# Transformer layer: causal biased attention, pooling branch, gated merge, convolutional feed-forward

A Trainium2 kernel in Tile, and a series of changes to it. Each change is traced through the code, then its result is given.

The kernel splits fp32 operands into `hi` and `lo` parts, and `mm3` forms a product of split operands with three PE matmuls; `seven` computes several large projections from seven half-size products. All matmul results go through eight one-bank `ps` slots, from which ScalarE and VectorE copy them to SBUF. In attention, `scores` runs two heads on separate 64-partition row halves, `maxima` adds the bias strips, `softmax` follows on ScalarE and `normalize` on VectorE and GpSimd, `trans` transposes the probabilities and `pv` applies them to the values. Data dependences are ordered by generated semaphores, while `tc.keep_in_program_order` and `tc.issue_after` shape the issue order on an engine. Pools opened after a `close()` reuse the SBUF that the closed pool held.

## The inputs

The reference program's inputs, by name, type and shape:

~~~text
x: float32 [1, 512, 1024]
w_in: float32 [1, 1024, 4096]
rel_bias: float32 [8, 32]
w_pool_group: float32 [1, 4, 128, 128]
pool_scale: float32 [1, 512]
w_branch_attn: float32 [1, 512, 1024]
w_branch_pool: float32 [1, 512, 1024]
w_out: float32 [1, 1024, 1024]
ln1_g: float32 [1, 1024]
ln1_b: float32 [1, 1024]
w_ffn_in: float32 [1, 1024, 5632]
conv_w: float32 [1, 3, 2816]
conv_b: float32 [1, 2816]
w_ffn_out: float32 [1, 2816, 1024]
ln2_g: float32 [1, 1024]
ln2_b: float32 [1, 1024]
~~~

## The kernel

This version passes the check below. Parts that the changes do not touch are left out, as marked.

~~~python
import math
from contextlib import ExitStack
import concourse.bass as bass
import concourse.tile as tile
from concourse import mybir
from concourse._compat import with_exitstack
F32 = mybir.dt.float32
F32R = mybir.dt.float32r
AF = mybir.ActivationFunctionType
ALU = mybir.AluOpType
PSUM = bass.MemoryType.PSUM
P = 128
S = 512
D = 1024
KT = D // P
NT = S // P
H = 8
DH = 64
DFF = 2816
NF = DFF // P
POOL_WINDOWS = (2, 4, 8, 16)
N_BUCKETS = 32
MAX_DISTANCE = 128
ALPHA = 2.0 ** 0.25
EPS = 1e-5
NEG = -1e30
STRIP = 640
PAD = 16
LEAD = 3
RING = 5
SLOT = D + 64
BESIDE = 2
TMP = 7
PLAIN = (3, 2)
WARM = 7
RAW = 1
KH = NF // 2
TAIL = 8
GSEVEN = 1
BRANCH = (("z", 0), ("z", 1), ("z", 2), ("br", 6), ("o", 0), ("o", 1), ("o", 2), ("br", 7))
SEVEN = tuple(range(2, 19))
COVER = 4
AHEAD = {"A": 4, "X": 5, "D": 6}
EARLY = {("i", 1, "X"): 3, ("i", 1, "D"): 2, ("i", 2, "A"): 3, ("i", 2, "X"): 2, ("i", 2, "D"): 3}
SUMMED = (("i", 1),)
PRODUCTS = ("T3", "B11", "B21", "T1", "T2", "B22", "T4")
@with_exitstack
def layer_kernel(ctx: ExitStack, tc: tile.TileContext, xT, x, w_v, w_c, rel_bias, invcnt, w_group,
                 pscale, w_br, w_out, lnr, w_fi, convp, w_fo, out):
    nc = tc.nc
    const = ctx.enter_context(tc.tile_pool(name="const", bufs=1))
    wp = ctx.enter_context(tc.tile_pool(name="wp", bufs=1))
    edge = ctx.enter_context(tc.tile_pool(name="edge", bufs=1, side="right"))
    edge.tile([P, 8], F32, name="edge_t")
    actp = ExitStack()
    act = actp.enter_context(tc.tile_pool(name="act", bufs=1, side="right"))
    ps = ctx.enter_context(tc.tile_pool(name="ps", bufs=8, space=PSUM))
    dram = ctx.enter_context(tc.tile_pool(name="dram", bufs=1, space=bass.MemoryType.DRAM))
    def bank(name):
        return ps.tile([P, S], F32, tag="ps", name=name)
    def flip(v):
        (pst, pn), (_, n) = v.ap
        return bass.AP(tensor=v.tensor, offset=v.offset + P - 1, ap=[[pst, pn], [P, n // P], [-1, P]])
    def split(hi, lo, src, copy=None):
        if copy:
            copy(hi, src)
        else:
            state["hi"] = nc.scalar.activation(hi, src, AF.Copy)
        state["lo"] = nc.vector.tensor_tensor(lo, src, hi.bitcast(F32), op=ALU.subtract)
        return state["lo"]
# ... lines 71 to 75 left out
    def add(key, *tiles):
        at[key] = len(chunks)
        chunks.extend(tiles)
    def add_seven(key, *two):
        pair_of[key] = two
        for q in "AXDY":
            add((*key, q), (key, q))
# ... lines 83 to 107 left out
    def slot(i, n, near=False):
        o = BESIDE if near else 0
        return tuple(wp.tile([P, SLOT], F32R, tag=f"w{q}", name=f"w{q}{i}", bufs=RING)[:, o:o + n]
                     for q in ("hi", "lo"))
    state = {"next": 0, "limit": WO0 - 1}
    def fetch(pool=None, early=None):
# ... lines 114 to 135 left out
        raw = wp.tile([P, D], F32, tag="wraw", name=f"wraw{i}", bufs=3)
        if pool is None:
            hi, lo = slot(i, D, FI0 <= i < FI0 + COVER)
        else:
            hi = pool.tile([P, D], F32R, name=f"whi{i}")
            lo = pool.tile([P, D], F32R, name=f"wlo{i}")
# ... lines 142 to 153 left out
    def araw(f):
        return wp.tile([P, D], F32, tag="wraw", name=f"araw{f}", bufs=3)
# ... lines 156 to 175 left out
    def fetch_seven(i, key, q):
# ... lines 177 to 194 left out
        return hi, lo
    def half(name, sl):
        return w_fo[int(name[1]) - 1, 2 - int(name[2])][:, sl]
    def piece(c):
        return slice(c * D, min((c + 1) * D, KH * S))
    def fetch_fo(i, name, c):
        sl = piece(c)
        n = sl.stop - sl.start
        step = {"T3": "=B11", "B11": "+B12", "T1": "+B22", "T2": "+B21", "T4": None}
        if name in step:
            raw = tw[:, sl]
        else:
            raw = wp.tile([P, D], F32, tag="wraw", name=f"wraw{i}", bufs=3)[:, :n]
            nc.sync.dma_start(raw, half(name, sl))
        hi, lo = slot(i, n)
        split(hi, lo, raw)
        then = step.get(name)
        if then and then[0] == "+":
            nc.gpsimd.dma_start(raw, half(then[1:], sl), accum_op=ALU.add)
        elif then:
            nc.sync.dma_start(raw, half(then[1:], sl))
        return hi, lo
    def weights(i):
        while state["next"] <= min(i + LEAD, state["limit"]):
            fetch()
        return ready[i]
    def mm3(out_, w, a, start, stop, pin=False, **kw):
        (wh, wl), (ah, al) = w, a
        ins = nc.tensor.matmul(out_, wh, ah, start=start, stop=False, **kw)
        if pin:
            tc.keep_in_program_order(ins)
        nc.tensor.matmul(out_, wh, al, start=False, stop=False, **kw)
        state["mm"] = nc.tensor.matmul(out_, wl, ah, start=False, stop=stop, **kw)
    def split3(v, a):
        return tuple(t.rearrange("p (a c) -> p a c", a=a) for t in v)
    t1, t2 = slice(0, 256), slice(256, 512)
    k1, k2 = slice(0, 4), slice(4, 8)
    parts = ("nT1", "T3", "nT2", "T4")
    def flush():
        if pending:
            pending.pop()()
    def t_form(n, tt, b11, b12, b21, b22, cut=True, c=slice(0, 256)):
        if n in ("nT1", "T3"):
            v, a = {"nT1": (b11, b11), "T3": (b12, b22)}[n]
            nc.vector.tensor_tensor(v, a, b12, op=ALU.subtract)
        else:
            v, a = {"nT2": (b22, b11), "T4": (b21, b22)}[n]
            nc.vector.scalar_tensor_tensor(v, a, -1.0, v, op0=ALU.mult, op1=ALU.subtract)
        if cut:
            split(*(t[:, :, c] for t in tt[n]), v)
        return v
    def s_mm(key, q, part, act_, b, start, pin=False):
        wh, wl = split3(weights(at[(*key, q)]), 4 if q == "D" else KT)
        for k in range(4):
            mm3(b, (wh[:, 4 * part + k, :], wl[:, 4 * part + k, :]), (act_[0][:, k, :], act_[1][:, k, :]),
                start and k == 0, k == 3, pin and k == 0, skip_group_check=not start)
    def seven_a(key, whole, y):
        ba, bc = (bank(f"s{q}{key[0]}{key[1]}") for q in "ac")
        s_mm(key, "A", 0, (whole[0][:, k1, t1], whole[1][:, k1, t1]), ba[:, 256:], True)
        nc.scalar.activation(y, ba[:, 256:], AF.Copy)
        s_mm(key, "A", 1, (whole[0][:, k2, t1], whole[1][:, k2, t1]), bc[:, :256], True)
        return ba, bc
    def seven(key, whole, tt, y, u, done, between=None, begun=None):
        ba, bc = begun or seven_a(key, whole, y)
        bb = bank(f"sb{key[0]}{key[1]}")
        chain, low, c11 = ba[:, 256:], bb[:, :256], bc[:, :256]
        def b_(k, t):
            return whole[0][:, k, t], whole[1][:, k, t]
        flush()
        s_mm(key, "X", 0, tt["T3"], low, True)
        state["low"] = nc.scalar.activation(u[:, t2], low, AF.Copy)
        s_mm(key, "Y", 0, tt["nT2"], chain, False)
        nc.scalar.activation(u[:, t1], chain, AF.Copy)
        s_mm(key, "D", 0, tt["T4"], low, False)
        nc.vector.tensor_tensor(u[:, t1], u[:, t1], low, op=ALU.add)
        if between:
            between()
        s_mm(key, "X", 1, tt["nT1"], chain, False, between)
        nc.vector.tensor_tensor(u[:, t2], u[:, t2], chain, op=ALU.add)
        state["add"] = nc.vector.tensor_tensor(ba[:, t1], y, c11, op=ALU.add)
        def close():
            s_mm(key, "Y", 1, b_(k2, t2), chain, False, between)
            done(ba, u)
        pending.append(close)
    xT_hi = act.tile([P, KT, S], F32R, tag="actT_hi", name="xT_hi")
    xT_lo = act.tile([P, KT, S], F32R, tag="actT_lo", name="xT_lo")
    keepp = ExitStack()
    keepz = keepp.enter_context(tc.tile_pool(name="keepz", bufs=1, reuse_waits="tile"))
    zT = keepz.tile([P, 4, S], F32, tag="zT", name="zT")
    quad = ExitStack()
    gq = quad.enter_context(tc.tile_pool(name="gq", bufs=1, side="right", reuse_waits="tile"))
    qraw = [gq.tile([P, D], F32, name=f"quad{n}") for n in range(4)]
    quads = [t.rearrange("p (k t) -> p k t", k=4) for t in qraw]
    gX, gD = gq.tile([P, D], F32, name="gX"), gq.tile([P, S], F32, name="gD")
    attn = ExitStack()
    av = attn.enter_context(tc.tile_pool(name="av", bufs=3, side="right", reuse_waits="tile"))
    strips = {}
    pooling = ExitStack()
    pb = pooling.enter_context(tc.tile_pool(name="pb", bufs=1, side="right", reuse_waits="tile"))
    wg = pb.tile([P, 4, P], F32, name="wg")
    phase = ExitStack()
    pw = phase.enter_context(tc.tile_pool(name="pw", bufs=1, reuse_waits="tile"))
    ti = {n: tuple(pw.tile([P, 4, 256], F32R, name=f"i{n}_{q}") for q in ("hi", "lo")) for n in parts}
    xr = [pw.tile([P, 4, S], F32, name=f"xr{n}") for n in range(2)]
    eps_t = const.tile([P, 1], F32, name="eps_t")
    nc.gpsimd.memset(eps_t, EPS)
    dummy = const.tile([P, 1], F32, name="dummy")
    nc.scalar.activation(dummy, eps_t, AF.Copy)
    wb_ = bank("warm_ps")
    for i in range(WARM):
        nc.tensor.matmul(wb_, *(nc.const_aps.tensor(1.0, [P, n], mybir.dt.bfloat16) for n in (P, S)),
                         start=True, stop=True)
    def load_x(kt, xk, c=slice(0, S), copy=None):
        state["x"] = nc.sync.dma_start(xk[:, c], xT[kt * P:(kt + 1) * P, c])
        state["xlo"] = split(xT_hi[:, kt, c], xT_lo[:, kt, c], xk[:, c], copy)
    for kt in range(KT):
        xk = xr[kt // 4][:, kt % 4, :]
        if kt == 0:
            load_x(kt, xk, slice(0, 256), nc.vector.tensor_copy)
            fetch(early=lambda: load_x(kt, xk, slice(256, 512), nc.vector.tensor_copy))
        else:
            load_x(kt, xk)
            if kt % 2 == 0:
                fetch()
    behind = ExitStack()
    behind.enter_context(tc.issue_after(state["x"].ins))
    rel = const.tile([H, N_BUCKETS], F32, name="rel")
    nc.sync.dma_start(rel, rel_bias)
    cinv = const.tile([P, PAD], F32, name="cinv")
    nc.sync.dma_start(cinv, bass.AP(tensor=invcnt.tensor, offset=invcnt.offset, ap=[[0, P], [1, PAD]]))
    psc = const.tile([P, 4], F32, name="psc")
    nc.sync.dma_start(psc, pscale)
    cvp = const.tile([P, NF, 4], F32, name="cvp")
    nc.sync.dma_start(cvp, convp)
    ident = const.tile([P, P], F32, name="ident")
    nc.gpsimd.memset(ident, 1.0)
    nc.gpsimd.affine_select(ident, ident, pattern=[[-1, P]], base=0, channel_multiplier=1,
                            compare_op=ALU.is_equal, fill=0.0)
    nc.sync.dma_start(wg, w_group)
    behind.close()
    F_d = dram.tile([H, STRIP], F32, name="F_d")
    def load_strip(h):
        strips[h] = av.tile([P, S], F32, tag="strip", name=f"strip{h}", bufs=4)
        nc.gpsimd.dma_start(strips[h], bass.AP(tensor=F_d.tensor, offset=F_d.offset + h * STRIP,
                                               ap=[[1, P], [1, S]]))
    def make_table():
        F_sb = av.tile([P, S], F32, tag="strip", name="F_sb", bufs=4)
# ... lines 342 to 355 left out
    def write_table(F_sb):
        nc.gpsimd.dma_start(F_d[:, :S], F_sb[:H, :])
    def write_end():
        neg = av.tile([P, S], F32, tag="strip", name="neg", bufs=4)
        nc.vector.memset(neg[:H, :STRIP - S], NEG)
        state["neg"] = nc.sync.dma_start(F_d[:, S:], neg[:H, :STRIP - S])
    state["limit"] = 3
    vv = av.tile([P, NT, H * DH], F32, name="vv", bufs=1)
# ... lines 364 to 385 left out
    QK = {}
    def split_heads(p, *behind):
        qh, ql, kh, kl = QK[p] = [av.tile([P, S], F32R, tag=t, name=f"{t}_{p}", bufs=1)
                                  for t in ("qh", "ql", "kh", "kl")]
        with ExitStack() as held:
            for ins in behind:
                held.enter_context(tc.issue_after(ins.ins))
            for hi, lo, raw, scale in ((kh, kl, raw_k[p], -1.0), (flip(qh), flip(ql), raw_q[p], DH ** -0.5)):
                nc.scalar.activation(hi, raw, AF.Copy, scale=scale)
                nc.vector.scalar_tensor_tensor(lo, raw, scale, hi.bitcast(F32), op0=ALU.mult, op1=ALU.subtract)
    sums = {}
    def pool_sum(j, b, sign=1.0, eng=None):
        eng = eng or nc.gpsimd
        w = POOL_WINDOWS[j]
        pt = pb.tile([P, PAD + S], F32, tag="tmp", name=f"pt{j}", bufs=TMP)
        nc.gpsimd.memset(pt[:, :PAD], 0.0)
        state["pt"] = nc.scalar.activation(pt[:, PAD:], b, AF.Copy, scale=sign)
        cur, sh = pt, 1
        while sh < w:
            nxt = pb.tile([P, PAD + S], F32, tag="tmp", name=f"pw{j}_{sh}", bufs=TMP)
            o = 2 * sh - 1
            state["sum"] = eng.tensor_tensor(nxt[:, o:], cur[:, o:], cur[:, o - sh:PAD + S - sh], op=ALU.add)
            cur, sh = nxt, 2 * sh
        sums[j] = pt, cur
    def pool_dif(j, *behind):
        w = POOL_WINDOWS[j]
        pt, cur = sums.pop(j)
        with ExitStack() as held:
            for ins in behind:
                held.enter_context(tc.issue_after(ins.ins))
            d, x_ = cur[:, PAD:], pt[:, PAD:]
            nc.vector.tensor_tensor(d[:, :w - 1], d[:, :w - 1], cinv[:, :w - 1], op=ALU.mult)
            nc.vector.scalar_tensor_tensor(d[:, w - 1:], d[:, w - 1:], 1.0 / w, x_[:, w - 1:], op0=ALU.mult,
                                           op1=ALU.subtract)
            nc.vector.tensor_tensor(d[:, :w - 1], d[:, :w - 1], x_[:, :w - 1], op=ALU.subtract)
            dif[j] = d
    def pool_out(j):
        b = bank(f"zb{j}")
        nc.tensor.matmul(b, wg[:, j, :], dif[j], start=True, stop=True)
        nc.scalar.activation(zT[:, j, :], b, AF.Copy, scale=psc[:, j:j + 1])
    def in_tile(kind, j):
        wh, wl = split3(weights(at[kind, j]), KT)
        b = bank(f"{kind}{j}")
        for kt in range(KT):
            mm3(b, (wh[:, kt, :], wl[:, kt, :]), (xT_hi[:, kt, :], xT_lo[:, kt, :]), kt == 0, kt == KT - 1)
        if kind == "p":
            return b
        else:
            gslot[j] = gates[:, len(gslot), :]
            nc.scalar.activation(gslot[j], b, AF.Copy)
    blocks = [xr[k][:, :, t] for k in range(2) for t in (t1, t2)]
    with tc.issue_after(state["xlo"].ins):
        formed = [t_form(parts[0], ti, *blocks, cut=False)]
    formed += [t_form(n, ti, *blocks, cut=False) for n in parts[1:3]]
    for n in range(2):
        split(*ti[parts[n]], formed[n])
    state["limit"] = at["i", 0, "A"]
    with tc.issue_after(state["lo"].ins), tc.issue_after(state["hi"].ins):
        fetch()
    formed.append(t_form(parts[3], ti, *blocks, cut=False))
    for n in range(2, 4):
        split(*ti[parts[n]], formed[n])
    with tc.issue_after(state["lo"].ins), tc.issue_after(state["hi"].ins):
        while state["next"] <= state["limit"]:
            fetch()
        table = make_table()
        write_end()
    homes["i", "X"] = lambda n: xr[0][:, n % 2 * 2:n % 2 * 2 + 2, :].rearrange("p a c -> p (a c)")
    homes["i", "D"] = lambda n: xr[1][:, n % 2, :]
    raw_q = {}
    raw_k = {}
    pool_sum(PLAIN[0], in_tile("p", PLAIN[0]), eng=nc.vector)
    state["limit"] = WO0 - 1
    behind_sum = ExitStack()
    behind_sum.enter_context(tc.issue_after(state["sum"].ins))
    behind_sum.enter_context(tc.issue_after(state["pt"].ins))
    second = in_tile("p", PLAIN[1])
    def heads_done(p, ba):
        raw_q[p] = qraw[p][:, :S]
        state["copy"] = nc.scalar.activation(raw_q[p], ba, AF.Copy)
    Ps = {}
    nms = {}
    exps = {}
    PTs = {}
    copies = {}
    offs = [0, P, 3 * P, 6 * P]
    def scores(p, between=None):
        two = (2 * p, 2 * p + 1)
        dst = {}
        for h in two:
            if h + 2 < H:
                load_strip(h + 2)
            b01 = bank(f"sc{h}_01")
            dst[h] = [b01[:, :2 * P], b01[:, 2 * P:], bank(f"sc{h}_2")[:, :3 * P], bank(f"sc{h}_3")]
        qh, ql, kh, kl = QK[p]
        for i in range(NT):
            if between and i == NT - 1:
                between()
            n = max(2, i + 1) * P
            q = slice(i * P, (i + 1) * P)
            for m, (a, b) in enumerate(((ql, kh), (qh, kl), (qh, kh))):
                for e, h in enumerate(two):
                    own = slice(e * DH, (e + 1) * DH)
                    with ExitStack() as held:
                        if between and not (e or m or i):
                            held.enter_context(tc.issue_after(state["mm"].ins))
                        ins = nc.tensor.matmul(dst[h][i], a[own, q], b[own, :n], start=m == 0, stop=m == 2)
                    if e or m or i:
                        tc.keep_in_program_order(ins)
        for h in two:
            maxima(h, dst[h], state["add"] if between else None)
    def maxima(h, dst, behind):
        pp = aw.tile([P, 10 * P], F32, tag="pp", name=f"pp{h}")
        nm = aw.tile([P, NT], F32, tag="nm", name=f"nm{h}")
        rs = aw.tile([P, NT], F32, tag="rs", name=f"rs{h}")
        for i in range(NT):
            n = (i + 1) * P
            with ExitStack() as held:
                if behind and i == 2:
                    held.enter_context(tc.issue_after(behind.ins))
                nc.vector.tensor_tensor_reduce(out=pp[:, offs[i]:offs[i] + n], in0=dst[i][:, :n],
                                               in1=strips[h][:, S - n:], scale=1.0, scalar=-3.0e38,
                                               op0=ALU.add, op1=ALU.max, accum_out=nm[:, i:i + 1])
        nms[h] = nc.vector.tensor_scalar(nm, nm, -1.0, None, op0=ALU.mult)
        Ps[h] = pp, nm, rs
    def softmax(h):
        pp, nm, rs = Ps[h]
        for i in range(NT):
            n = (i + 1) * P
            exps[h] = nc.scalar.activation(pp[:, offs[i]:offs[i] + n], pp[:, offs[i]:offs[i] + n], AF.Exp,
                                           bias=nm[:, i:i + 1], accum_out=rs[:, i:i + 1])
    def normalize(h):
        pp, nm, rs = Ps[h]
        with ExitStack() as held:
            if h > 1:
                held.enter_context(tc.issue_after(copies[(h & ~1) - 2][1].ins))
            nc.vector.reciprocal(rs, rs)
        for i in range(NT):
            n = (i + 1) * P
            state["norm"] = nc.gpsimd.tensor_scalar(pp[:, offs[i]:offs[i] + n], pp[:, offs[i]:offs[i] + n], rs[:, i:i + 1], 1.0,
                                    op0=ALU.mult, op1=ALU.mult)
    begun = {}
    def own(n):
        return xr[1][:, 2, n % 2 * 256:n % 2 * 256 + 256]
    def begin(n):
        begun[n] = seven_a(("i", n), (xT_hi, xT_lo), own(n))
        flush()
    for n in range(1 + pairs):
        if n == 0:
            u, done = xr[1][:, 3, :], lambda ba, u: pool_sum(0, ba)
        else:
            u = raw_k[n - 1] = qraw[n - 1][:, S:]
            done = lambda ba, u, p=n - 1: heads_done(p, ba)
        seven(("i", n), (xT_hi, xT_lo), ti, own(n), u, done, begun=begun.get(n))
        if n == 0:
            behind_sum.close()
            pool_dif(PLAIN[0], state["Y"])
            pool_sum(PLAIN[1], second)
            with tc.issue_after(state["acc"].ins):
                write_table(table)
        elif n == 1:
            pool_out(PLAIN[0])
            pool_dif(PLAIN[1], state["add"])
            pool_dif(0, state["add"])
            pool_sum(1, xr[1][:, 3, :], -1.0)
            add1 = state["add"]
        elif n == 2:
            pool_out(PLAIN[1])
            pool_dif(1, add1)
            with tc.issue_after(state["acc"].ins):
                load_strip(0)
                load_strip(1)
            split_heads(0, state["add"], state["copy"])
        elif n == 3:
            pool_out(0)
            pool_out(1)
            pooling.close()
            aw = attn.enter_context(tc.tile_pool(name="aw", bufs=4, side="right", reuse_waits="tile"))
            scores(0, lambda: begin(pairs))
            split_heads(1)
    phase.close()
    keep = keepp.enter_context(tc.tile_pool(name="keep", bufs=1, reuse_waits="tile"))
    gates = keep.tile([P, H, S], F32, name="gates")
    oT_lo = keep.tile([P, 4, S], F32R, name="oT_lo")
    zT_hi = keep.tile([P, 4, S], F32R, name="zT_hi")
    zT_lo = keep.tile([P, 4, S], F32R, name="zT_lo")
    ap = attn.enter_context(tc.tile_pool(name="ap", bufs=2, reuse_waits="tile"))
    toff = {0: 0, 1: S, 3: S + 3 * P, 2: 2 * S}
    def trans(h):
        pp = Ps[h][0]
        PT = ap.tile([P, 10 * P], F32, tag="PT", name=f"PT{h}")
        bk = [bank(f"tr{h}_{n}") for n in range(3)]
        for kb in (0, 1, 3, 2):
            o = toff[kb]
            for i in range(kb, NT):
                c = o + (i - kb) * P
                nc.tensor.transpose(bk[c // S][:, c % S:c % S + P], pp[:, offs[i] + kb * P:offs[i] + (kb + 1) * P],
                                    ident)
        one = nc.scalar.activation(PT[:, :S], flip(bk[0]), AF.Copy)
        with ExitStack() as held:
            if h + 2 < H:
                held.enter_context(tc.issue_after(nms[h + 2].ins))
            nc.vector.tensor_copy(PT[:, S:2 * S], flip(bk[1]))
            copies[h] = one, nc.vector.tensor_copy(PT[:, 2 * S:], flip(bk[2][:, :2 * P]))
        PTs[h] = PT
    def pv(p, behind=False):
        b = bank(f"ob{p}")
        late_first = (2, 3, 1, 0)
        for kb in late_first:
            n = (NT - kb) * P
            for e in (1, 0):
                h = 2 * p + e
                state["pv"] = nc.tensor.matmul(b[e * DH:(e + 1) * DH, kb * P:], vv[:, kb, h * DH:(h + 1) * DH],
                                 PTs[h][:, toff[kb]:toff[kb] + n], start=kb == late_first[0],
                                 stop=kb == late_first[-1], skip_group_check=True)
                if behind:
                    tc.keep_in_program_order(state["pv"])
        split(oT_hi[:, p, :], oT_lo[:, p, :], b)
        state["o"] = state["hi"], state["lo"]
    branch = {}
    def br_mm(f, br, b=None, ks=range(4), pin=False):
        key, o = (("br", f), 4 * br) if f >= 6 else (("oz"[br], f // 2), f % 2 * 4)
        wh, wl = split3(weights(at[key]), KT)
        b = b or bank(f"br{f}_{br}")
        for k in ks:
            src = (zT_hi[:, k, :], zT_lo[:, k, :]) if br else (oT_hi[:, k, :], oT_lo[:, k, :])
            mm3(b, (wh[:, o + k, :], wl[:, o + k, :]), src, k == 0, k == 3, pin and k == ks[0])
        return b
    def early_fetch(h, limit):
        state["limit"] = limit
        n = min(h + 3 - h % 2, H - 1)
        with ExitStack() as held:
            for ins in (nms[n], exps[n], *copies.get(h, copies.get(h - 1, ()))):
                held.enter_context(tc.issue_after(ins.ins))
            weights(limit)
    def early_branch(f):
        t = branch[f, 1] = gates[:, 2 * GSEVEN + f, :]
        nc.vector.tensor_copy(t, br_mm(f, 1))
    with tc.issue_after(state["low"].ins):
        softmax(0)
    normalize(0)
    with tc.issue_after(exps[0].ins):
        flush()
    softmax(1)
    normalize(1)
    for h in range(H):
        pair, late = divmod(h, 2)
        if not late and h + 2 < H:
            scores(pair + 1)
            if h:
                pv(pair - 1, True)
            if h + 4 < H:
                split_heads(pair + 2, nms[h + 3])
            for n in range(2):
                softmax(h + 2 + n)
        if fill:
            state["limit"] = at["z", 0]
            in_tile(*fill.pop(0))
        elif h < H - 1:
            early_fetch(h, at["z", 0] + h // 2)
            early_branch(h - 2 * GSEVEN)
        with ExitStack() as held:
            if h and not late:
                if h + 2 >= H:
                    pv(pair - 1)
                held.enter_context(tc.issue_after(state["pv"].ins))
            trans(h)
        if not late and h + 2 < H:
            for n in range(2):
                normalize(h + 2 + n)
        if h in (3, 5):
            i = h // 2 - 1
            tc.keep_in_program_order(nc.sync.dma_start(
                out[i * P:(i + 1) * P, :], bass.AP(tensor=lnr.tensor, offset=lnr.offset + 3 * D, ap=[[0, P], [1, D]])))
        if h == 0:
            with tc.issue_after(nms[2].ins), tc.issue_after(exps[0].ins):
                for k in range(4):
                    split(zT_hi[:, k, :], zT_lo[:, k, :], zT[:, k, :])
            oT_hi = keepz.tile([P, 4, S], F32R, tag="zT", name="oT_hi")
        if h == 5:
            with tc.issue_after(state["norm"].ins):
                for n, (k, t) in enumerate(((k1, t1), (k1, t2), (k2, t1), (k2, t2))):
                    nc.gpsimd.dma_start(quads[n], xT[k.start * P:k.stop * P, t].rearrange("(k p) t -> p k t", p=P))
                homes["g", "X"], homes["g", "D"] = lambda f: gX, lambda f: gD
                for q in "XD":
                    coming[q].remove(("g", GSEVEN))
# ... lines 672 to 677 left out
    pv(H // 2 - 1)
    attn.close()
    bra = ExitStack()
    bp = bra.enter_context(tc.tile_pool(name="bp", bufs=1, reuse_waits="tile"))
    more = bp.tile([P, 7, S], F32, name="more")
    product = bp.tile([P, S], F32, name="product")
    second = bp.tile([P, D], F32, name="second")
    homes["g", "X"] = lambda f: second
    coming["X"].remove(("g", GSEVEN + 1))
    fetch_raw(("g", GSEVEN + 1), "X")
    homes.pop(("g", "X"))
    gx = quad.enter_context(tc.tile_pool(name="gx", bufs=1, reuse_waits="tile"))
    tg = {"nT1": tuple(gx.tile([P, 4, 256], F32R, name=f"gnT1_{q}") for q in ("hi", "lo"))}
    gx.tile([P, 256], F32, name="gx_gap")
    for n in parts[1:]:
        tg[n] = tuple(gx.tile([P, 4, 256], F32R, name=f"g{n}_{q}") for q in ("hi", "lo"))
    state["limit"] = at["o", 2]
    with tc.issue_after(copies[H - 1][0].ins), tc.issue_after(copies[H - 1][1].ins):
        weights(state["limit"])
    state["limit"] = WO0 - 1
    mts = {}
    def merged(f, a, b):
        nc.gpsimd.tensor_tensor(a, b, a, op=ALU.add)
        mts[f] = a
    unused = [more[:, n, :] for n in range(7)]
    forms = list(parts)
    order = [(6, 1), (6, 0)] + [(f, 0) for f in range(6)]
    for n, (f, br) in enumerate(order):
# ... lines 706 to 726 left out
    def gate_done(f, ba, u):
        if f < KT - 1:
            for br, v, scale in ((0, ba, 1.0), (1, u, -1.0)):
                nc.scalar.activation(v, v, AF.Sigmoid, scale=scale)
                nc.vector.tensor_tensor(branch[f, br], branch[f, br], v, op=ALU.mult)
            merged(f, branch[f, 0], branch[f, 1])
            unused.append(branch[f, 1])
        else:
            for br, v, scale in ((0, ba, 1.0), (1, u, -1.0)):
                gslot[8 * br + f] = unused.pop(0)
                nc.scalar.activation(gslot[8 * br + f], v, AF.Sigmoid, scale=scale)
    last_bank = []
    def first_half():
        last_bank.append(br_mm(KT - 1, 1, None, range(2), True))
# ... lines 741 to 749 left out
    ext = actp.enter_context(tc.tile_pool(name="ext", bufs=1, side="right"))
    mx_hi = act.tile([P, KT, S], F32R, tag="actT_hi", name="mx_hi")
    mx_lo = act.tile([P, KT, S], F32R, tag="actT_lo", name="mx_lo")
# ... lines 753 to 760 left out
    hw = ctx.enter_context(tc.tile_pool(name="hw", bufs=1, reuse_waits="tile"))
    xs = hw.tile([P, NT, D], F32, name="xs")
    for i in range(NT):
        nc.gpsimd.dma_start(xs[:, i, :], x[i * P:(i + 1) * P, :])
    def ln_rows(r):
        t = hw.tile([P, 2, D], F32, tag="lnb", name=f"lnb{r}")
        nc.gpsimd.dma_start(t, bass.AP(tensor=lnr.tensor, offset=lnr.offset + r * D, ap=[[0, P], [D, 2], [1, D]]))
        nc.gpsimd.tensor_scalar(t[:, 0, :], t[:, 0, :], -0.5, None, op0=ALU.mult)
        return t
    lnb = ln_rows(0)
    ypool = ctx.enter_context(tc.tile_pool(name="ypool", bufs=1, reuse_waits="tile"))
    ytiles = [ypool.tile([P, S], F32, name=f"y{j}") for j in range(2)]
    hp = ExitStack()
    hTp = hp.enter_context(tc.tile_pool(name="hTp", bufs=1, reuse_waits="tile"))
    hT_hi = hTp.tile([P, KT, S], F32R, name="hT_hi")
    hT_lo = hTp.tile([P, KT, S], F32R, name="hT_lo")
    hr = ExitStack()
    hraw = hr.enter_context(tc.tile_pool(name="hr", bufs=1, reuse_waits="tile")).tile([P, KT, S], F32, name="hraw")
    st = const.tile([P, NT, 4, 6], F32, name="st")
    mv = const.tile([P, NT, 2], F32, name="mv")
    rstd = const.tile([P, NT, 2], F32, name="rstd")
    def add_residual(i, c0, c1, b):
        sl = xs[:, i, c0:c1]
        nc.vector.scalar_tensor_tensor(sl, sl, ALPHA, b, op0=ALU.mult, op1=ALU.add)
        for q in range(c0 // 256, c1 // 256):
            nc.vector.bn_stats(st[:, i, q, :], xs[:, i, q * 256:(q + 1) * 256])
    def moments(i):
        mu, var = mv[:, i, 0:1], mv[:, i, 1:2]
        nc.vector.bn_aggr(mv[:, i, :], st[:, i].rearrange("p a b -> p (a b)"))
        nc.scalar.activation(rstd[:, i, 0:1], var, AF.Sqrt, bias=eps_t)
        shifted = st[:, i, 0, 0:1]
        nc.vector.tensor_scalar(shifted, var, EPS, None, op0=ALU.add)
        return mu, shifted
    def invert(i, var, pin=lambda ins: ins):
        r, t = rstd[:, i, 0:1], rstd[:, i, 1:2]
        pin(nc.vector.reciprocal(r, r))
        pin(nc.vector.scalar_tensor_tensor(t, r, var, r, op0=ALU.mult, op1=ALU.mult))
        pin(nc.vector.scalar_tensor_tensor(t, t, 3.0, r, op0=ALU.subtract, op1=ALU.mult))
        return t
    def centre(i, c, mu, src=None):
        return nc.vector.scalar_tensor_tensor(xs[:, i, c], xs[:, i, c] if src is None else src, mu, lnb[:, 0, c],
                                              op0=ALU.subtract, op1=ALU.mult)
    def rescale(i, c, r):
        return nc.vector.scalar_tensor_tensor(xs[:, i, c], xs[:, i, c], r, lnb[:, 1, c], op0=ALU.mult, op1=ALU.add)
    left, right, most, rest = (slice(a, b) for a, b in ((0, 512), (512, D), (512, 768), (768, D)))
    def scale_out(i):
        mu, var = moments(i)
        centre(i, slice(0, D), mu)
        r = invert(i, var)
        nc.scalar.activation(xs[:, i, :], xs[:, i, :], AF.Copy, scale=r)
        nc.gpsimd.dma_start(out[i * P:(i + 1) * P, :], xs[:, i, :], accum_op=ALU.add)
    def share_out(i):
        mu, var = moments(i)
        centre(i, slice(0, D), mu)
        r = invert(i, var)
        nc.scalar.activation(xs[:, i, right], xs[:, i, right], AF.Copy, scale=r)
        rescale(i, left, r)
        nc.gpsimd.tensor_tensor(xs[:, i, right], xs[:, i, right], lnb[:, 1, right], op=ALU.add)
# ... lines 819 to 831 left out
    def ln1_vec(i, wb):
        for n in range(2):
            add_residual(i, n * 512, (n + 1) * 512, wb[n])
        mu, var = moments(i)
        for c in (left, right):
            centre(i, c, mu)
        r = invert(i, var)
        for c in (left, right):
            state["ln"] = rescale(i, c, r)
    def ln1_T(i):
        for n in range(2):
            b = bank(f"ht{i}_{n}")
            for k in range(4):
                kt = 4 * n + k
                nc.tensor.transpose(b[:, k * P:(k + 1) * P], xs[:, i, kt * P:(kt + 1) * P], ident)
            b = b.rearrange("p (a c) -> p a c", a=4)
            split(hT_hi[:, 4 * n:4 * n + 4, i * P:(i + 1) * P], hT_lo[:, 4 * n:4 * n + 4, i * P:(i + 1) * P], b)
            nc.scalar.activation(hraw[:, 4 * n:4 * n + 4, i * P:(i + 1) * P], b, AF.Copy)
    def wo_mm(wb, i, k):
        wh, wl = ready[WO0 + k]
        t = slice(i * P, (i + 1) * P)
        for n in range(2):
            c = slice(n * 512, (n + 1) * 512)
            mm3(wb[n], (mx_hi[:, k, t], mx_lo[:, k, t]), (wh[:, c], wl[:, c]), k == 0, k == KT - 1)
# ... lines 856 to 876 left out
    def fi_mm(j, b, t):
        wh, wl = split3(weights(at["f", j // 2, "au"[j % 2]]), KT)
        for kt in range(KT):
            mm3(b[:, t], (wh[:, kt, :], wl[:, kt, :]), (hT_hi[:, kt, t], hT_lo[:, kt, t]), kt == 0, kt == KT - 1)
    def gated(j, a, u, sign=None):
        y = ytiles[j % 2]
        nc.scalar.activation(y, a, AF.Identity, bias=cvp[:, j, 3:4], scale=cvp[:, j, 2:3])
        nc.vector.scalar_tensor_tensor(y[:, 1:], a[:, :S - 1], cvp[:, j, 1:2], y[:, 1:], op0=ALU.mult, op1=ALU.add)
        nc.vector.scalar_tensor_tensor(y[:, 2:], a[:, :S - 2], cvp[:, j, 0:1], y[:, 2:], op0=ALU.mult, op1=ALU.add)
        nc.scalar.activation(y, y, AF.Gelu)
        if sign:
            nc.vector.scalar_tensor_tensor(fT[:, j, :], y, sign, u, op0=ALU.mult, op1=ALU.mult)
        else:
            nc.vector.tensor_tensor(fT[:, j, :], y, u, op=ALU.mult)
    def side(kh, c, t):
        return fT[:, kh * KH + c.start:kh * KH + c.stop, t]
    def side_split(n, c, src):
        split(sd[n][0][:, c, :], sd[n][1][:, c, :], src)
    def rd(c):
        return rb if c.start == 8 else ra[:, c, :]
    actp.close()
    fw = ctx.enter_context(tc.tile_pool(name="fw", bufs=1, side="right", reuse_waits="tile"))
    fT = fw.tile([P, NF, S], F32, name="fT")
    spp = ExitStack()
    sp = spp.enter_context(tc.tile_pool(name="sp", bufs=1, side="right", reuse_waits="tile"))
    tt = {n: tuple(sp.tile([P, 4, 256], F32R, name=f"{n}_{q}") for q in ("hi", "lo"))
          for n in ("nT1", "T3", "nT2", "T4")}
    NC = (KH + 1) // 2
    cuts = [slice(k, min(k + 4, KH)) for k in range(0, KH, 4)]
    tail = {COVER // 2 + n: NF - 3 * (n + 1) for n in range(4)}
    def x_home(f):
        if f in tail:
            return fT[:, tail[f]:tail[f] + 2, :].rearrange("p a c -> p (a c)")
        return xu.tile([P, D], F32, tag="xraw", name=f"xraw{f}", bufs=2)
    def d_home(f):
        return fT[:, tail[f] + 2, :] if f in tail else xu.tile([P, S], F32, tag="draw", name=f"draw{f}", bufs=2)
    homes["f", "X"], homes["f", "D"] = x_home, d_home
    for f in list(tail)[:2]:
        for q in "XD":
            coming[q].remove(("f", f))
            fetch_raw(("f", f), q)
    def first(f):
        n = min(tail.values()) - 1
        return fT[:, n, f % 2 * 256:f % 2 * 256 + 256]
    def forms(i):
        c = slice(i % 2 * P, i % 2 * P + P)
        a, b = (slice(o + c.start, o + c.stop) for o in (0, 256))
        for n in parts:
            t_form(n, tt, *(hraw[:, k, t] for k in (k1, k2) for t in (a, b)), c=c)
# ... lines 926 to 948 left out
    xu = xus.enter_context(tc.tile_pool(name="xu", bufs=1, reuse_waits="tile"))
    last = max(SEVEN)
    for f in SEVEN:
        y = first(f) if f in tail else xu.tile([P, 256], F32, tag="p1", name=f"p1f{f}", bufs=2)
# ... lines 953 to 955 left out
    for f in range(last + 1, NF):
        for j in range(2 * f, 2 * f + 2):
            hb[j] = bank(f"fi{j}")
            fi_mm(j, hb[j], slice(0, S))
            if pending:
# ... lines 961 to 963 left out
                sq = ctx.enter_context(tc.tile_pool(name="sq", bufs=1, side="right", reuse_waits="tile"))
                tw = sq.tile([P, KH * S], F32, name="tw")
                sd = [tuple(sq.tile([P, KH, 256], F32R, name=f"sd0_{q}") for q in ("hi", "lo"))]
                rb = sq.tile([P, 3, 256], F32, name="rb")
                ra = hw.tile([P, 8, 256], F32, tag="lnb", name="ra")
# ... lines 969 to 989 left out
    fp = ctx.enter_context(tc.tile_pool(name="fp", bufs=1, reuse_waits="tile"))
    sd.append(tuple(fp.tile([P, KH, 256], F32R, name=f"sd1_{q}") for q in ("hi", "lo")))
    def prep_b22(c):
        nc.vector.scalar_tensor_tensor(rd(c), rd(c), -1.0, side(1, c, t1), op0=ALU.mult, op1=ALU.subtract)
        side_split(1, c, rd(c))
# ... lines 995 to 1001 left out
    def operands(n, i, k):
        wh, wl = ready[FO0 + n * NC + k // 2]
        o = (k % 2) * S
        t = slice(i * P, (i + 1) * P)
        h, l = sd[n % 2]
        return (h[:, k, t], l[:, k, t]), wh[:, o:o + S], wl[:, o:o + S]
    def fo_mm(n, b, i, k, start, stop, c=slice(0, S), skip=False):
        a, wh, wl = operands(n, i, k)
        mm3(b, a, (wh[:, c], wl[:, c]), start, stop, skip_group_check=skip)
    def product(n, bs, start=True):
        for k in range(KH):
            if k % 2 == 0:
                weights(FO0 + n * NC + k // 2)
            if prep[n] and k % 4 == 1:
                prep[n](cuts[k // 4])
            for i in range(2):
                fo_mm(n, bs[i], i, k, start and k == 0, k == KH - 1, skip=not start)
    def gather(i, c0, c1, b, sign, first, last):
        sl = xs[:, i, c0:c1]
        if first:
            nc.vector.scalar_tensor_tensor(sl, sl, ALPHA, b, op0=ALU.mult,
                                           op1=ALU.add if sign > 0 else ALU.subtract)
        else:
            nc.vector.tensor_tensor(sl, sl, b, op=ALU.add if sign > 0 else ALU.subtract)
        if last:
            for q in range(c0 // 256, c1 // 256):
                nc.vector.bn_stats(st[:, i, q, :], xs[:, i, q * 256:(q + 1) * 256])
    def gather_all(bs, *parts):
        for i in range(2):
            for row, col, sign, first, last in parts:
                gather(2 * row + i, col * S, (col + 1) * S, bs[i], sign, first, last)
    def store(i):
        for eng, cs in ((nc.sync, left), (nc.scalar, right)):
            eng.dma_start(out[i * P:(i + 1) * P, cs], xs[:, i, cs])
# ... lines 1036 to 1058 left out
    def last_mm(k, c):
        fo_mm(6, cut[c], 1, k, k == 0 and not c, k == KH - 1, slice(c * 256, (c + 1) * 256), c > 0)
# ... lines 1061 to 1077 left out
def _bucket_runs():
    b = _bucket_of_dist()
    runs = []
    for v in b:
        if runs and runs[-1][0] == v:
            runs[-1][1] += 1
        else:
            runs.append([int(v), 1])
    return runs
def _bucket_of_dist():
    import numpy as np
    n = np.arange(S)
    max_exact = N_BUCKETS // 2
    nf = np.maximum(n, 1).astype(np.float64)
    large = max_exact + np.floor(np.log(nf / max_exact) / math.log(MAX_DISTANCE / max_exact)
                                 * (N_BUCKETS - max_exact) + 1e-9).astype(np.int64)
    return np.where(n < max_exact, n, np.minimum(large, N_BUCKETS - 1))
def kernel(x, w_in, rel_bias, w_pool_group, pool_scale, w_branch_attn, w_branch_pool, w_out, ln1_g, ln1_b,
# ... lines 1096 to 1101 left out
    wi = np.asarray(w_in)[0]
    def cols(w):
        k, n = w.shape
        return c(w.reshape(k // P, P, n // P, P).transpose(2, 1, 0, 3)).reshape(n // P, P, k)
    def branches(*two):
        w = cols(np.concatenate(two, axis=0)).reshape(KT, P, 2, D // 2)
        half = {"o": 0, "z": 1}
        tiles = [w[j].reshape(P, D) if n == "br" else np.concatenate([w[2 * j + e, :, half[n]] for e in range(2)], axis=1)
                 for n, j in BRANCH]
        return c(np.stack(tiles))
# ... lines 1112 to 1132 left out
    args = {n: nc.dram_tensor(f"in_{n}", a.shape, mybir.dt.from_np(a.dtype), kind="ExternalInput").ap()
            for n, a in arrays.items()}
    out = nc.dram_tensor("out_0", (S, D), F32, kind="ExternalOutput").ap()
# ... lines 1136 to 1140 left out
~~~

## The check

Each version is built for the chip and then run in the instruction-level simulator with its race detector on. The run must end, and the outputs must be finite and agree with the reference within bounds. A version can fail by a data race (a PSUM bank conflict among them), a semaphore race, a deadlock, NaN or inf, wrong values, a read of memory that it has not written, or a refusal by the build. The simulator fills memory that was never written with NaN and refuses most reads of bytes that still belong to an earlier tile. Tile gives a tile its slot at its first write; tiles of one tag take their slots in the order in which the code first writes them, while other ready work may be reordered; a deadlock over slots is found when the kernel is built.

## Change 1, to the kernel above

~~~diff
--- before.py
+++ after.py
@@ -575,12 +575,21 @@
         pp = Ps[h][0]
         PT = ap.tile([P, 10 * P], F32, tag="PT", name=f"PT{h}")
         bk = [bank(f"tr{h}_{n}") for n in range(3)]
+        blocks = {n: [] for n in range(3)}
         for kb in (0, 1, 3, 2):
-            o = toff[kb]
             for i in range(kb, NT):
-                c = o + (i - kb) * P
-                nc.tensor.transpose(bk[c // S][:, c % S:c % S + P], pp[:, offs[i] + kb * P:offs[i] + (kb + 1) * P],
-                                    ident)
+                c = toff[kb] + (i - kb) * P
+                blocks[c // S].append((c % S, offs[i] + kb * P))
+        rows = [(n, blk) for n in range(3) for blk in blocks[n]]
+        late = [(n, blk) for n, a, b in ((1, 0, 3), (2, 0, 2), (0, 0, 4), (1, 3, 4)) for blk in blocks[n][a:b]]
+        ins = None
+        for two in zip(rows, late):
+            for e, (n, (c, o)) in enumerate(two):
+                own_ = slice(e * DH, (e + 1) * DH)
+                ins, last = nc.tensor.transpose(bk[n][:, c + e * DH:c + (e + 1) * DH], pp[own_, o:o + P],
+                                                ident[own_, own_]), ins
+                if last:
+                    tc.keep_in_program_order(ins)
         one = nc.scalar.activation(PT[:, :S], flip(bk[0]), AF.Copy)
         with ExitStack() as held:
             if h + 2 < H:
~~~

`trans(h)` now transposes each block as two 64-partition halves, pairing lower halves in `rows` order with upper halves in `late` order, all but the first kept in program order. Two things are to be checked: whether `rows` and `late` together fill every column of `bk` that the copies read, and whether neighbouring transposes on different row halves always write different banks.

`toff` places four blocks in `bk[0]`, four in `bk[1]` and two in `bk[2]`. `rows` lists all ten in bank order, and `late` takes slices of 3, 2, 4 and 1 blocks, again ten with none repeated. A lower half fills 64 columns from `c` and an upper half the next 64. So 512, 512 and 256 columns are written, and the copies read nothing unwritten.

Pairs 0 to 2 put lower halves in `bk[0]` and upper halves in `bk[1]`. Pair 3 writes `bk[0]` and `bk[2]`, and pair 4 opens with a lower half into `bk[1]`. Immediate neighbours do differ in bank. The upper half of pair 2 and the lower half of pair 4, however, both write `bk[1]`, with two transposes between them.

`tc.keep_in_program_order(ins)` fixes issue order and carries no semaphore wait, and no reader of `bk[1]` stands between the two. The Trainium skill's page "PSUM — Partial Sum Buffer" says that different row tiles may not access one bank at once and that software must synchronise them. Nothing does here, so `trans(0)` holds a data race.

Verdict: it fails with a data race.

Result: the version failed with a data race.

~~~text
PsumBankConflict: PSUM bank conflict (core 0): PE WRITE(tr0_1_1242) and the earlier PE WRITE(tr0_1_1242) both use PSUM bank 3, partitions 0-31, and nothing orders them: the earlier instruction is PE instruction #658 and engine PE is only synchronized with PE instructions through #615. PSUM collision: two Tensor Engine matmuls from different row tiles (stationary operands at SBUF partitions 64 and 0, tiling mode 64x128) write the same PSUM bank quadrant (partitions 0-127 and 0-127) without ordering. The PE array runs different row tiles of one tiling mode concurrently; on trn2 this is NRT error 1004 (PSUM_COLLISION) at 4 or more fp32 columns per matmul and silently wrong sums at 1-2 columns. Order the two with a semaphore wait, or put them on different banks. (neuron-cc's scheduler fences such pairs, in a pass concourse does not run; Tile serializes the accesses to each PSUM bank.)
[cut]
~~~

## Change 2, to the kernel above

~~~diff
--- before.py
+++ after.py
@@ -575,18 +575,28 @@
         pp = Ps[h][0]
         PT = ap.tile([P, 10 * P], F32, tag="PT", name=f"PT{h}")
         bk = [bank(f"tr{h}_{n}") for n in range(3)]
-        for kb in (0, 1, 3, 2):
-            o = toff[kb]
-            for i in range(kb, NT):
-                c = o + (i - kb) * P
-                nc.tensor.transpose(bk[c // S][:, c % S:c % S + P], pp[:, offs[i] + kb * P:offs[i] + (kb + 1) * P],
-                                    ident)
-        one = nc.scalar.activation(PT[:, :S], flip(bk[0]), AF.Copy)
+        blocks = [(toff[kb] + (i - kb) * P, offs[i] + kb * P) for kb in (0, 1, 3, 2) for i in range(kb, NT)]
+        tiled, plain = blocks[:8], blocks[8:]
+        for n, (c, o) in enumerate(plain):
+            ins = nc.tensor.transpose(bk[2][:, n * P:(n + 1) * P], pp[:, o:o + P], ident)
+            if n:
+                tc.keep_in_program_order(ins)
+        for n, (c, o) in enumerate(tiled):
+            for e in range(2):
+                half = slice(e * DH, (e + 1) * DH)
+                tc.keep_in_program_order(nc.tensor.transpose(bk[e][:, n * DH:(n + 1) * DH], pp[half, o:o + P],
+                                                             ident[half, half]))
+        def halves(e):
+            (pst, pn), _ = bk[e].ap
+            back = bass.AP(tensor=bk[e].tensor, offset=bk[e].offset + DH - 1, ap=[[pst, pn], [DH, 8], [-1, DH]])
+            to = PT[:, :8 * P].rearrange("p (b q) -> p b q", q=P)[:, :, (1 - e) * DH:(2 - e) * DH]
+            return to, back
+        one = nc.scalar.activation(*halves(0), AF.Copy)
         with ExitStack() as held:
             if h + 2 < H:
                 held.enter_context(tc.issue_after(nms[h + 2].ins))
-            nc.vector.tensor_copy(PT[:, S:2 * S], flip(bk[1]))
-            copies[h] = one, nc.vector.tensor_copy(PT[:, 2 * S:], flip(bk[2][:, :2 * P]))
+            nc.vector.tensor_copy(PT[:, 8 * P:], flip(bk[2][:, :2 * P]))
+            copies[h] = one, nc.vector.tensor_copy(*halves(1))
         PTs[h] = PT
     def pv(p, behind=False):
         b = bank(f"ob{p}")
~~~

`trans(h)` now transposes two blocks whole into `bk[2]` and the other eight as 64-partition halves into `bk[0]` and `bk[1]`, which `halves(e)` copies to `PT`. Two things are to be checked: whether `halves(e)` puts each reversed half at the `PT` columns where `pv` expects it, and whether the pinned transposes can always obtain their `ps` slots.

`blocks` has ten entries with `c` running 0, 128, up to 1152, so entry `n` of `tiled` belongs at `PT` column 128n, and `plain` at 1024 and 1152. `bk[e]` holds rows 64e to 64e+63 of block `n` at columns 64n to 64n+63. `back` starts at column 63 and steps by -1, while `to` is columns 64–127 of a block for `e` = 0 and 0–63 for `e` = 1. Row q lands at column 127 − q, exactly the reversal `flip` gives a whole block. With `PT[:, 8 * P:]` all 1280 columns that `pv` reads are written.

The first writes go to `bk[2]`, `bk[0]`, `bk[1]`, three slots of eight. Every bank written before them, `warm_ps` apart, which nothing reads, has its reader earlier in the code: `maxima` for `scores`, `split` for `pv`, copies for `vv`, `pool_out`, `in_tile`, `early_branch` and the previous `trans`, and `flush()` closed `pending`. `nms[h + 2]` also comes from earlier `scores`. No pinned transpose waits on later work.

Rows 0–63 write only `bk[0]` and rows 64–127 only `bk[1]`, so row tiles running together never share a bank.

Verdict: it passes the check.

Result: the version passed the check.

## Change 3, on top of change 2

~~~diff
--- before.py
+++ after.py
@@ -595,8 +595,8 @@
         with ExitStack() as held:
             if h + 2 < H:
                 held.enter_context(tc.issue_after(nms[h + 2].ins))
-            nc.vector.tensor_copy(PT[:, 8 * P:], flip(bk[2][:, :2 * P]))
-            copies[h] = one, nc.vector.tensor_copy(*halves(1))
+            nc.vector.tensor_copy(PT[:, S:2 * S], flip(bk[1]))
+            copies[h] = one, nc.vector.tensor_copy(PT[:, 2 * S:], flip(bk[2][:, :2 * P]))
         PTs[h] = PT
     def pv(p, behind=False):
         b = bank(f"ob{p}")
~~~

In `trans(h)` the two vector copies become flips of all of `bk[1]` into `PT[:, S:2 * S]` and of `bk[2]` into `PT[:, 2 * S:]`, while the scalar copy stays `halves(0)`. Two things are to be checked: whether the three copies together write every `PT` column that `pv` reads, and whether the layout of `bk[1]` is the one that `flip` assumes.

`halves(0)` writes columns 64–127 of each of the eight blocks in `PT[:, :8 * P]`. The vector copies write 512–1023 and 1024–1279. Columns 0–63, 128–191, 256–319 and 384–447 receive no write. `pv(0, True)` takes `kb` in the order 2, 3, 1, 0 with `e` = 1 first; its first three values of `kb` read only columns from 512 up, all written. At `kb` = 0 it reads `PTs[1][:, 0:512]`, 256 columns of which nobody wrote.

`ap` opens after `phase.close()`, in the space of `pw`. `keep` takes 40 KiB per partition, the size of `ti` plus `xr[0]`, and the two 5 KiB `PT` slots follow. The second, at 45–50 KiB, lies partly over `xr[1]` at 40–48 KiB. The unwritten columns still belong to `xr[1]`, so the read is refused.

`bk[1]` holds the upper 64 rows of all eight blocks, whereas `flip` assumes four whole blocks. Columns 512–1023 are therefore wrong too, but wrong values show only in the output comparison, so the refused read is met first.

Verdict: it reads memory that it has not written, or goes out of bounds.

Result: the version read memory that it had not written, or went out of bounds.

~~~text
RuntimeError: Attempt to read data for sbuf tensor PT1_1310 (id: 158) accessed memory that's potentially conflicting with
  - xr1_107 (line 298, id: 25)
~~~
